# A change to a kernel

A Trainium2 kernel in raw Bass. Each change is traced through the code before it is run; then its result is given, and at the end why.

## The inputs

From the reference program:

~~~python
D_MODEL = 1024
BATCH = 1
SEQ = 256
DEPTH = 1
HEAD_DIM = 64
N_HEADS_A = D_MODEL // (2 * HEAD_DIM)
N_HEADS_B = D_MODEL // (2 * HEAD_DIM)
WIDTH_A = N_HEADS_A * HEAD_DIM
WIDTH_B = N_HEADS_B * HEAD_DIM
MIX_WIDTH = WIDTH_A + WIDTH_B
N_IDX_HEADS = 8
IDX_DIM = 64
TOPK_MAX = 256
D_FF = 2816
N_BUCKETS = 32
MAX_DISTANCE = 128
SPARSE_BLOCK = 32
SB_BLOCK = 128
N_SUBLAYERS = 3
N_MOD = 3 * N_SUBLAYERS
EPS = 1e-6
IN_SIZES = [WIDTH_A, WIDTH_A, WIDTH_A, N_IDX_HEADS * IDX_DIM, IDX_DIM, N_IDX_HEADS,
            WIDTH_B, WIDTH_B, WIDTH_B]
IN_COLS = sum(IN_SIZES)
IN_SPLITS = list(np.cumsum(IN_SIZES)[:-1])
DEPTH_2 = 2
N_A = DEPTH_2 // 2
N_B = DEPTH_2 - N_A
DIFF_HEADS = 8
DIFF_HEAD_DIM = 64
DIFF_V_DIM = 2 * DIFF_HEAD_DIM
DIFF_QK_WIDTH = DIFF_HEADS * 2 * DIFF_HEAD_DIM
DIFF_V_WIDTH = DIFF_HEADS * DIFF_V_DIM
MLA_HEADS = 8
MLA_NOPE = 128
MLA_ROPE = 64
MLA_V = 128
Q_LORA = 384
KV_LORA = 256
D_FF_2 = 4 * D_MODEL
ROPE_THETA = 10000.0
SUBLN_EPS = 1e-5
def setup_inputs(seed=0):
    out = dict(first_inputs(seed))
    for name, value in second_inputs(seed + 1).items():
        if name != "x":
            out[name + "_2"] = value
    return out
def setup_inputs(seed=0):
    import zlib
    import numpy as np
    out = dict(_drawn_inputs(seed))
    spreads = {}
    factors = {'g_out_b': 3.159,
     'attn_norm_g_2': 3.169,
     'lambda_q2_2': 8.0,
     'lambda_k2_2': 6.884,
     'subln_g_2': 4.569,
     'kv_in_norm_g_2': 8.0,
     'kv_norm_g_2': 8.0,
     'q_norm_g_2': 8.0,
     'mlp_norm_g_2': 2.743,
     'final_norm_g_2': 7.879,
     'lambda_q1_2': 6.194,
     'lambda_k1_2': 3.055}
    for name, (base, spread) in spreads.items():
        noise = np.random.default_rng([zlib.crc32(name.encode()), seed]).standard_normal(out[name].shape)
        drawn = base * np.exp(spread * noise) if base else spread * noise
        out[name] = __import__('jax').numpy.asarray(drawn.astype(out[name].dtype))
    for name, factor in factors.items():
        out[name] = (out[name] * factor).astype(out[name].dtype)
    return out
~~~

## The kernel

This version passes the check below. Parts that the changes do not touch are left out, as marked.

~~~python
from collections import Counter, namedtuple
from contextlib import ExitStack
import numpy as np
import concourse.bass as bass
from concourse import mybir
P = 128
D = 1024
T = 256
UW = 1024
CW = 2 * UW
NR = 5
NS = 5
# ... lines 13 to 26 left out
COLS = {}
# ... lines 28 to 30 left out
    COLS[_name] = _at
# ... lines 32 to 41 left out
LAST = 3
# ... lines 43 to 45 left out
        for _ in range(2):
# ... lines 47 to 89 left out
        self.at, self.free = at, []
class Places:
    def __init__(self, items):
        self.items, self.leaving = list(items), []
    def take(self):
        return self.items.pop(0)
    def give(self, place, *free):
        place.free = list(free)
# ... lines 98 to 107 left out
class Side:
    def __init__(self, width, gap=2, cost=0):
        self.width, self.gap, self.cost, self.now = width, gap, cost, 0
        self.waiting, self.active = [], []
    def add(self, part, when=lambda: True):
        self.waiting.append((part, when))
# ... lines 114 to 121 left out
    def begin(self):
        for n, (part, when) in enumerate(self.waiting):
# ... lines 124 to 130 left out
        for _ in range(2):
# ... lines 132 to 135 left out
    def step(self, begin=True):
# ... lines 137 to 139 left out
        at, part = self.active.pop(0)
# ... lines 141 to 146 left out
def schedule():
# ... lines 148 to 151 left out
    def add(kind, **fields):
        key = (kind, *fields)
        if key not in SHAPES:
            SHAPES[key] = namedtuple("Step", ("kind", *fields))
        steps.append(SHAPES[key](kind, *fields.values()))
    def tick(name, n=1):
        counts[name] += n
        return name, counts[name]
# ... lines 160 to 163 left out
    def latest(*tokens):
        best = {}
        for name, value in tokens:
            best[name] = max(value, best.get(name, 0))
        return list(best.items())
    banks = Places([Place(b) for b in range(4, 8)])
    fix = [Place(b) for b in range(4)]
    def open_fix():
        banks.items[:] = banks.items + fix
    def close_fix():
        for b in fix:
            banks.items.remove(b)
# ... lines 176 to 181 stand in the diff
            return
        pos["chunk"] += 1
        free = [t for u in (2 * (n - NR), 2 * (n - NR) + 1) for t in raw_free.get(u, [])]
        add("load", chunk=n, free=latest(*free))
    def feed(until=None, limit=100):
        while not hold and limit and pos["unit"] < (until or len(stream)):
            limit -= 1
            n, w = pos["unit"], pos["split"]
            kind, m = stream[n]
            if kind == "ada":
                k = ada_count[m]
                ada_count[m] += 1
                ada_done[m, k] = tick("ada")
                raw_free[n] = [ada_done[m, k]]
                add("ada", chunk=n // 2, side=n % 2, m=m, k=k)
            elif kind == "pad":
                raw_free[n] = []
            else:
                if w >= NS and w - NS not in released:
# ... lines 201 to 207 stand in the diff
                load_chunk()
    def one_unit():
        hold.clear()
        feed(limit=1)
        hold.append(0)
    def unit(name):
        feed()
        w = pos["used"]
        assert weights[w] == name and w < pos["split"], (weights[w], name)
        pos["used"] += 1
        return w
# ... lines 219 to 223 left out
    def block(b, at, w, parts, between=None):
        cuts = [range(8)] if between is None else [range(0, 4), range(4, 8)]
        for n, ks in enumerate(cuts):
            if n:
                between()
            add("block", b=b.at, free=b.free if n == 0 else [], at=at, w=w, parts=parts.name, tiles=[(k, k) for k in ks],
                ready=[parts.t[k] for k in ks], start=n == 0, stop=n == len(cuts) - 1,
                done="used" if n == len(cuts) - 1 else None)
        return release(w)
    def wide_block(b, w, parts, ks=range(8)):
        add("wide", b=b.at, free=b.free if ks[0] == 0 else [], w=w, ks=list(ks), ready=[parts.t[k] for k in ks],
            start=ks[0] == 0, stop=ks[-1] == 7, done="used" if ks[-1] == 7 else None)
    def last_units(names, meeting, cross, between=None):
        units, meets, done = [], [], [[None, None], [None, None]]
        order = [(n, 0, f) for n in range(LAST) for f in range(2)] + [(n, 1, f) for f in range(2) for n in range(LAST)]
        if not cross.halves:
            order = [(0, 0, 0), (0, 0, 1), (1, 0, 0), (1, 0, 1), (0, 1, 0), (2, 0, 0), (2, 0, 1), (1, 1, 0), (2, 1, 0),
                     (0, 1, 1), (1, 1, 1), (2, 1, 1)]
        for n, i, f in order:
# ... lines 243 to 247 left out
            act, ready = meets[n]
            ends = "used" if (i, f) == (1, 1) else "acc" if n == LAST - 1 else None
# ... lines 250 to 261 left out
    def rows_times(names, chunks, parts, beside=None, cross=None, between=None, lead=None):
# ... lines 263 to 266 left out
        done, start = [[None, None], [None, None]], 0
        def unit_half(n, w, i, act, ready):
            last = n == len(names) - 1
            for f in range(2):
                ends = "used" if (i, f) == (1, 1) else "acc" if last else None
# ... lines 272 to 297 left out
        for n in range(start, len(names)):
# ... lines 299 to 301 left out
            act, ready = pair(chunks[n])
# ... lines 303 to 315 left out
    def rstd(ssq, width, n, eps, after, eps_t=None):
# ... lines 317 to 319 left out
    def normed(src, dst, n, eps, after, eps_t=None):
# ... lines 321 to 329 left out
        return tick("dg")
    def turn(at, chunks, after):
        held = [banks.take() for _ in range(chunks)]
        tok = {}
        for i in range(2):
            for c in range(chunks):
# ... lines 336 to 344 stand in the diff
        return lo
    def part_scaled(held, outs):
        last = {}
        for step in range(len(held) + len(outs) - 1):
            for n, (parts, scale) in enumerate(outs):
                c = step - n
                if 0 <= c < len(held):
                    b, tk = held[c]
                    last[c] = chunk_parts(parts, c, b, last.get(c, tk), (scale[0], scale[1] + c), None, n == len(outs) - 1)
    def ada_columns(m, at, after=()):
        add("mod_add", m=m, at=at, ada=ada_done[m, 7], after=list(after))
        return tick("mod")
    def scale_columns(m, at, g, after=()):
# ... lines 358 to 368 left out
    def gate_back(k, slot, after=()):
        add("gate_back", k=k, slot=slot, sent=gate_sent[0], after=list(after))
        return f"gate{slot}", 16 * (1 + k // 2)
    class Crossing:
        halves = True
        def __init__(self, outs, slot=None, gate=None, table=None, factor=None):
# ... lines 375 to 424 left out
        def ends(self, i):
            self.r[i] = root(self.p[i], self.summed)
        def scale(self, i):
# ... lines 428 to 445 left out
        def split(self, i, *pairs):
# ... lines 447 to 454 left out
        def first(self, done):
# ... lines 456 to 494 left out
        def lead(self):
# ... lines 496 to 499 left out
            feed(limit=1)
            self.split(1, 1)
            if not self.free:
                self.split(0, 2, 3)
            self.split(1, 2, 3)
            feed()
    class Whole(Crossing):
        halves = False
        def part(self, i, f, tok):
            self.done.setdefault(i, {})[f] = tok
# ... lines 510 to 522 stand in the diff
            hold.clear()
            close_fix()
            feed(None, limit)
    class Ending(Crossing):
        def whole(self, i):
            for f in range(2):
# ... lines 529 to 534 left out
        def first(self, done):
# ... lines 536 to 548 left out
        free = hid["free"].pop(s)
# ... lines 550 to 557 left out
        hi, lo = tick("hhi"), tick("hlo")
# ... lines 559 to 568 left out
        free = hid["free"].pop(s)
# ... lines 570 to 579 left out
        hi, lo = tick("hhi"), tick("hlo")
# ... lines 581 to 583 left out
    def first_two(names, parts, lag):
        held, units = [banks.take(), banks.take()], [unit(n) for n in names]
# ... lines 586 to 590 left out
        return held, [release(w) for w in units]
    def rows_first(name, parts, lead):
        done, ts = rows_times([(name + "r", k) for k in range(8)], range(8), parts, lead=lead), []
# ... lines 594 to 611 left out
    def feed_forward(name, blocks, gated, parts, cross, extra=None, made=(), ahead=None, turned=None):
        now = dict(enumerate(made))
        hid["ring"] = 8 if gated else 5
        order = ffn_steps(blocks, len(made), 1 if gated else 2) if turned is None else ffn_steps(blocks, 4, 1, 2)
        for what, j in order[:-LAST]:
            if what == "pair" and j == 5 and turned is not None:
                now.update(turned())
            if what == "down":
                s, ready = now[j]
# ... lines 621 to 634 left out
            elif j not in now:
# ... lines 636 to 640 left out
                else:
                    held, ts = [], []
# ... lines 643 to 660 left out
    for _ in range(NR):
# ... lines 662 to 664 left out
    n1 = Chunks("n1")
    banks.items = [banks.items[n] for n in (3, 0, 1, 2)]
# ... lines 667 to 676 left out
    held = fix + [banks.take() for _ in range(4)]
    for b, names in zip(held[4:], ([], [("silu", 1)], [("silu", 2)], [])):
        b.free = names
# ... lines 680 to 682 left out
    for k in range(8):
# ... lines 684 to 690 left out
        hi, lo = tick("nhi"), tick("nlo" if lane == "dve" else "nlo_p")
        add("first_chunk", k=k, src=zs[k][0:2] if k == 0 else None, full=zs[k][3], cols=t_cols, z=tick("z0"), hi=hi, lane=lane)
        n1.t[k] = [hi, lo]
# ... lines 694 to 702 left out
        order = by_column[k]
# ... lines 704 to 752 left out
        for _ in range(4):
# ... lines 754 to 759 left out
        tk = tick("tab")
# ... lines 761 to 764 left out
        for _ in range(12):
# ... lines 766 to 779 left out
    cross = Crossing([(n1, ("mod", 16), ("mod", 24), lambda: latest(got["sh1"], got["sc1"]))], 0, lambda: got["g0"], "ln")
    feed_forward("ffn0_", DFF // P, True, n1, cross, during_ffn0, made, first_gates)
    rooms = Places([Place(n) for n in range(8)])
    side = Side(5)
# ... lines 784 to 789 left out
        tk = tick("pt")
# ... lines 791 to 799 left out
        tk = tick("pv")
# ... lines 801 to 804 left out
    def index_part():
        t_s = [[], []]
        for hh in range(8):
# ... lines 808 to 812 left out
            add("index", hh=hh, b=b.at, free=b.free, q=t_q[8 + hh // 2], ki=t_ki, full=tk, room=rl.at, room_free=rl.free, relu=t,
                was=list(t_s), wi=wi)
# ... lines 815 to 835 left out
        b, tk = banks.take(), tick("spl")
# ... lines 837 to 847 left out
        b, tk = times_v(pt, "va", 64, 64 * hh, [t, t_va])
# ... lines 849 to 854 left out
        b, tk = banks.take(), tick("stl")
# ... lines 856 to 860 left out
        b2, tk = banks.take(), tick("stc")
# ... lines 862 to 868 left out
        b, tk = times_v(lg, "vb", 64, 64 * hh, [t, t_vb])
# ... lines 870 to 873 left out
    done = rows_times([("in_v", k) for k in range(8)], range(8), n1, modulations, lead=cross.lead)
    t_slot = ("xg", counts["xg"])
    for r_ in rooms.items:
        r_.free = latest(*(t for k in range(8) for t in n1.t[k]))
# ... lines 878 to 886 left out
        tk = tick("acc") if i == 0 else ("used", w + 1)
# ... lines 888 to 923 left out
        side.add(stick_head(hh), lambda hh=hh: ripe(12 + hh // 2, 16 + hh // 2))
# ... lines 925 to 927 left out
        side.add(sparse_head(hh), lambda hh=hh: ripe(hh // 2, 4 + hh // 2) and sel_at and side.now >= sel_at[0] + 3)
# ... lines 929 to 932 left out
        tk = block(b, 0, unit(("in_t", j)), n1, side.nudge)
# ... lines 934 to 951 left out
    cross = Crossing([(n1, ("mod", 0), ("mod", 8), lambda: latest(got["sh2"], got["sc2"]))], 1, lambda: got["g1"], "silu")
# ... lines 953 to 958 left out
    cross = Crossing([(n1, ("cl", COLS["attn_g"]), None, list)], 0, lambda: got["g2"], "ln")
    feed_forward("ffn1_", DFF // P, True, n1, cross, modulations, (), other_gates, turned)
    n2 = Chunks("n2")
# ... lines 962 to 968 left out
        tk = tick("tabs")
# ... lines 970 to 977 left out
        at, t_tables = by
# ... lines 979 to 996 left out
    done = rows_times([("v", k) for k in range(8)], range(8), n1, during_v, lead=cross.lead)
# ... lines 998 to 1009 left out
    def diff_head(hh):
        parts, held = [], [banks.take(), banks.take()]
# ... lines 1012 to 1027 left out
        b, tk = times_v(pt, "vd", P, P * hh, [t, *t_vd])
# ... lines 1029 to 1038 left out
        tk = tick("dot")
# ... lines 1040 to 1042 left out
    side = Side(5)
# ... lines 1044 to 1049 left out
        side.add(diff_head(hh), lambda hh=hh: ripe(hh, 8 + hh) and (hh < 6 or len(halves) > 1))
# ... lines 1051 to 1064 left out
    while banks.leaving:
        side.step(False)
    cross = Whole([(n1, ("cl", COLS["mlp_g"]), None, list)])
    rows_times([("o_a", k) for k in range(8)], range(8), n2, None, cross, between_halves)
    cross.finish()
    def norms_later(cross):
        count = []
        def extra():
            count.append(0)
# ... lines 1074 to 1083 stand in the diff
    for i in range(2):
        e_, (v, t) = stat(), cross.v[i]
# ... lines 1086 to 1092 stand in the diff
            eps, t = eps_of[i]
            b = fix[widths_kv[name][3] + i]
            t = normed((b.at, 0), (i, at), width, eps, [acc_of[name, i]], t)
            b.free = [t]
            ts.append(t)
        return ts
    ckv, cq = Chunks("ckv"), Chunks("cq")
    for name, f, last in [("dkv", f, 1) for f in range(2)] + [("dq", f, 3) for f in range(4)]:
        w = unit((name, f))
        if (name, f) == ("dq", 2):
            hold.append(0)
        parts, per, width, at = widths_kv[name]
        for i in range(2):
            b = fix[at + i]
            ends = "used" if i else "acc" if f == last else None
            add("low", i=i, b=b.at, free=b.free if f == 0 else [], w=w, parts=parts.name, chunks=range(per * f, per * f + per),
                ready=[parts.t[per * f + k] for k in range(per)], width=width, start=f == 0, stop=f == last, done=ends)
            if ends:
# ... lines 1111 to 1121 stand in the diff
    tk = block(b, 0, unit(("dkr", 0)), n1)
    rope = roped(("kr", 0), False, b, tk, 1.0, by_r)
    next(rope)
    t_kn = {}
    for f in range(2):
        w = unit(("ukn", f))
        for g in range(2):
            b = banks.take()
            n = 4 * f + 2 * g
            ends = "used" if g else "acc"
# ... lines 1132 to 1140 left out
    feed(limit=1)
# ... lines 1142 to 1144 left out
    done = rows_times([("ukv", k) for k in range(2)], range(2), ckv)
# ... lines 1146 to 1153 left out
        b, tk = banks.take(), tick("ltl")
# ... lines 1155 to 1164 left out
        b, tk = banks.take(), tick("pv")
# ... lines 1166 to 1169 left out
    side = Side(5, 2, 0.8)
# ... lines 1171 to 1173 left out
        side.add(latent_head(hh), lambda hh=hh: hh in t_qn and ripe(8 + hh, hh // 2))
    units, pend = [], None
    for n, blk in enumerate(UQ_ORDER):
        if n == len(UQ_ORDER) - 3:
            banks.retire(fix)
        b = banks.take()
        for k in range(3):
            m = 3 * n + k
            if m % 8 == 0:
                units.append(unit(("uq", m // 8)))
            w = units[m // 8]
            ends = "used" if m % 8 == 7 or m == 35 else "blk" if k == 2 else None
            add("block", b=b.at, free=b.free if k == 0 else [], at=0, w=w, parts="cq", tiles=[(k, m % 8)], ready=[cq.t[k]],
# ... lines 1187 to 1193 stand in the diff
                if pend is not None and blk % 2 and blk < 8:
                    t_q[pend[0]], born[pend[0]] = next(pend[1]), side.now
                    pend = None
                side.nudge(0.72)
        if blk < 8:
            born[8 + blk], t_q[8 + blk] = side.now, None
            add("latent_q", blk=blk, b=b.at, full=tk)
            t_qn[blk] = t = tick("qna" if blk % 2 else "qnd")
            banks.give(b, t)
        else:
            rope = roped(("qr", blk - 8), True, b, tk, 192.0 ** -0.5, (None, None))
# ... lines 1205 to 1210 stand in the diff
    rows_times([("o_b", k) for k in range(8)], range(8), o2, None, cross, lambda: side.nudge(1.4))
    add("final_load", after=("ltl", counts["ltl"]))
    cross.finish()
    feed_forward("mlp1_", DFF2 // P, False, n1, Ending([], factor=cross), norms_later(cross))
    assert pos["used"] == len(weights), (pos, len(weights))
    return steps
SEMAPHORES = (
    "raw0", "raw1", "raw2", "raw3", "raw4", "crow", "columns", "x0", "x1", "const", "late", "rel", "rows_out", "table_in",
# ... lines 1219 to 1234 left out
    def wait_ge(self, name, value):
        if value > self.seen.get(name, 0):
            self.seen[name] = value
            self.e.wait_ge(self.sems[name], value)
    def room(self, free):
        for name, value in free:
            self.wait_ge(name, value)
class Tiles:
# ... lines 1243 to 1245 left out
        self.raw = sb("raw", [P, NR, CW])
        self.whi = sb("whi", [P, NS, UW], F32R)
        self.wlo = sb("wlo", [P, NS, UW], F32R)
        self.h = sb("h", [P, 2, D])
        self.tmp = sb("tmp", [P, 2, D])
        self.both = sb("both", [P, 2, 8, T], F32R)
# ... lines 1252 to 1263 left out
        self.cl = sb("cl", [P, NCOLS])
        self.mod = sb("mod", [P, 48])
        self.st = sb("st", [P, 400])
# ... lines 1267 to 1290 left out
        self.rows = self.arena[:, 10752:11776].rearrange("p (i w) -> p i w", i=2)
# ... lines 1292 to 1296 left out
    def bank(self, b):
        return self.pacc[:, b, :] if b < 4 else self.psum[b - 4][:, :]
    def const(self, name, rows=P):
# ... lines 1300 to 1306 left out
    def stat(self, at, n=1):
        return self.st[:, at:at + n]
    def factor(self, where):
# ... lines 1310 to 1312 left out
    def unit(self, w, a, b):
        return self.whi[:, w % NS, a:b], self.wlo[:, w % NS, a:b]
    def chunk(self, what, k):
# ... lines 1316 to 1332 left out
    def tokens(self, what, k, i):
        return tuple(a[:, i * P:(i + 1) * P] for a in self.chunk(what, k))
    def pair(self, what, g, i):
        hi, lo = {"n1": (self.nhi, self.nlo)}[what]
# ... lines 1337 to 1342 left out
def sync_program(nc, q, S, m, steps, d):
# ... lines 1344 to 1346 left out
    for st in steps:
        if st.kind == "load":
            q.room(st.free)
            n = st.chunk % NR
            e.dma_start(m.raw[:, n, :], d["stream"][st.chunk]).then_inc(S[f"raw{n}"], 16)
# ... lines 1352 to 1363 left out
def tensor_program(nc, q, S, m, steps):
    e = q.e
    ident, ones = m.const("ident"), m.const("ones")
    def mul(o, a, b, start=False, stop=False):
        return e.matmul(o, a, b, start=start, stop=stop)
    def thrice(o, a, b, start, stop):
        mul(o, a[0], b[0], start)
        mul(o, a[0], b[1])
        return mul(o, a[1], b[0], False, stop)
# ... lines 1373 to 1383 left out
    for st in steps:
        kind = st.kind
        if kind == "first_rows":
            for c in range(8):
                for i in range(2):
# ... lines 1389 to 1391 left out
                    if i:
                        t.then_inc(S["xt"], 1)
        elif kind == "first_blocks":
            x = m.chunk("n1", st.k)
            for four in range(4):
# ... lines 1397 to 1400 left out
                for n, ((a, c), (j, u)) in enumerate(passes):
                    w = st.units[u]
                    q.wait_ge(("hi", "lo")[a], w + 1)
                    q.wait_ge(*st.ready[c])
                    if st.k == 0:
                        q.room(st.free[j])
                    first = st.k == 0 and u == 0 and (a, c) == (0, 0)
# ... lines 1408 to 1410 left out
        elif kind == "first_last":
            x = m.chunk("n1", st.k)
            for u, w in enumerate(st.units):
                for a, c in ((0, 0), (1, 0), (0, 1)):
                    q.wait_ge(("hi", "lo")[a], w + 1)
                    q.wait_ge(*st.ready[c])
                    last = (a, c) == (0, 1)
# ... lines 1418 to 1450 left out
        elif kind == "passes":
            x, order = m.tokens(*st.act, st.i), ((0, 0), (0, 1), (1, 0)) if st.late_x else ((0, 0), (1, 0), (0, 1))
            for n, (a, b) in enumerate(order):
                q.wait_ge(*(st.lo if a else st.hi))
                q.wait_ge("lo" if b else "hi", st.w + 1)
                for f in range(2):
                    if n == 0:
                        q.room(st.free[f])
                    t = mul(m.bank(2 * st.i + f), x[a], m.unit(st.w, 512 * f, 512 * f + 512)[b], st.start and n == 0)
            if st.done:
                t.then_inc(S[st.done], 1)
        elif kind == "low":
            q.wait_ge("lo", st.w + 1)
            q.room(st.free)
            for n, k in enumerate(st.chunks):
                q.room(st.ready[n])
                t = thrice(m.bank(st.b)[:, 0:st.width], m.tokens(st.parts, k, st.i), m.unit(st.w, n * st.width, (n + 1) * st.width),
                           st.start and n == 0, st.stop and n == len(st.chunks) - 1)
            if st.done:
                t.then_inc(S[st.done], 1)
        elif kind == "latent_keys":
            q.wait_ge("lo", st.w + 1)
            q.room(st.free)
            q.room(st.ready)
            for c in range(2):
                for k in range(2):
                    tile = 4 * st.g + 2 * c + k
                    t = thrice(m.bank(st.b)[:, c * T:(c + 1) * T], m.unit(st.w, tile * P, tile * P + P), m.chunk("ckv", k), k == 0, k == 1)
# ... lines 1479 to 1486 left out
        elif kind == "turn":
            q.wait_ge(*st.after)
            q.room(st.free)
            e.transpose(m.bank(st.b)[:, st.i * P:(st.i + 1) * P], m.tmp[:, st.i, st.at:st.at + P], ident).then_inc(S["turn"], 1)
        elif kind == "x_turn":
            q.wait_ge(*st.after)
            q.room(st.free)
            rows = {"h": m.h, "tmp": m.tmp}[st.src]
            for c in range(2):
                k = 2 * st.g + c
                t = e.transpose(m.bank(st.b)[:, c * P:(c + 1) * P], rows[:, st.i, k * P:(k + 1) * P], ident)
            t.then_inc(S["xt"], 1)
# ... lines 1499 to 1505 stand in the diff
            q.room(st.bank)
            for i in range(2):
                q.wait_ge(*st.rows[i])
                for c in range(2):
                    j = 2 * st.n + c
                    t = e.transpose(m.bank(st.b)[:, c * T + i * P:c * T + i * P + P], m.rows[:, i, j * P:(j + 1) * P], ident)
# ... lines 1512 to 1626 left out
def scalar_program(nc, q, S, m, steps, d):
# ... lines 1628 to 1630 left out
    e.dma_start(m.cl[:, :], d["cols"]).then_inc(S["columns"], 16)
    e.preload_act_table(ACT.Silu)
    def copy(o, a, **how):
        return e.activation(o, a, ACT.Copy, **how)
    for st in steps:
        kind = st.kind
        if kind == "split":
            c = st.chunk
# ... lines 1639 to 1645 stand in the diff
                e.activation(m.silu_c[:, half(f)], m.bank(4 + f), ACT.Silu).then_inc(S["silu"], 1)
                if f == 0:
                    for i in range(2):
                        q.wait_ge(f"x{i}", 16)
                        e.activation(m.tmp[:, i, :], m.h[:, i, :], ACT.Square, accum_out=m.st[:, i:i + 1]).then_inc(S["hsq"], 1)
            q.wait_ge("const", 16)
            copy(m.identr[:, :], m.const("ident")).then_inc(S["idr"], 1)
        elif kind == "first_rows":
            q.wait_ge(*st.r_t)
            copy(m.tmp[:, 1, :], m.h[:, 1, :], scale=m.stat(st.r + 1)).then_inc(S["arow"], 1)
        elif kind == "columns":
            if st.k:
                k = st.k
                q.wait_ge("columns", 16)
                q.wait_ge(*st.shift)
                e.activation(m.mod[:, 8 + k:9 + k], m.adac[:, k:k + 1], ACT.Identity,
                             bias=m.factor(("cl", COLS["b_ada"] + k))).then_inc(S["cols"], 1)
                q.wait_ge("gain", 1)
                q.wait_ge(*st.scale)
                e.activation(m.mod[:, k:k + 1], m.adac[:, 8 + k:9 + k], ACT.Identity, bias=m.mod[:, 40 + k:41 + k],
                             scale=m.factor(("cl", COLS["g_pre"] + k))).then_inc(S["cols"], 1)
        elif kind == "first_chunk":
# ... lines 1668 to 1672 left out
            e.activation(z, src, ACT.Identity, bias=m.mod[:, 8 + k:9 + k], scale=m.mod[:, k:k + 1]).then_inc(S["z0"], 1)
            q.wait_ge(*st.z)
            copy(m.nhi[:, k, :], z).then_inc(S["nhi"], 1)
        elif kind == "rest_of_rows":
            for c in range(1, 8):
                q.wait_ge(*st.full[c])
                b, at = st.src[c]
                copy(m.zs[:, c, :], m.bank(b)[:, at:at + T]).then_inc(S["zrow"], 1)
# ... lines 1681 to 1684 left out
        elif kind == "hidden_square":
            q.wait_ge(*st.after)
            q.room(st.free)
            copy(m.sg[:, st.m, :], m.bank(st.b)[:, T:2 * T]).then_inc(S["lows"], 1)
        elif kind == "hidden_gated":
            q.wait_ge(*st.t_gate)
            q.room(st.free)
            copy(m.sg[:, st.m, :], m.bank(st.gate)[:, T:2 * T]).then_inc(S["lows"], 1)
            q.wait_ge(*st.t_up)
            copy(m.ul[:, st.m, :], m.bank(st.up)[:, T:2 * T]).then_inc(S["lows"], 1)
            q.wait_ge("sums", st.summed[1] - 1)
            e.activation(m.sg[:, st.m, :], m.sg[:, st.m, :], ACT.Silu).then_inc(S["sg"], 1)
        elif kind == "hidden_parts":
            q.wait_ge(*st.after)
            q.room(st.free)
            copy(m.chunk("hid", st.s)[0], m.hm[:, st.m, :]).then_inc(S["hhi"], 1)
        elif kind == "gated_rows":
            q.wait_ge(*st.gate_t)
            e.activation(m.rows[:, st.i, :], m.bank(st.gate), ACT.Silu).then_inc(S["rsilu"], 1)
        elif kind == "rows_turned":
            q.wait_ge(*st.full)
            q.room(st.free)
            hi = (m.hhi, m.mhi)[st.n]
            copy(hi[:, 0:2, :], m.bank(st.b).rearrange("p (c t) -> p c t", c=2)).then_inc(S["hhi"], 1)
        elif kind == "part":
            q.wait_ge(*st.after)
            if st.scale_t:
# ... lines 1712 to 1718 stand in the diff
            e.activation(m.tmp[:, i, at:at + st.n], m.bank(st.src[0])[:, 0:st.n], ACT.Square,
                         accum_out=m.stat(st.ssq)).then_inc(S["nsq"], 1)
        elif kind == "half_square":
            q.wait_ge(*st.after)
            e.activation(m.arena[:, st.junk:st.junk + 512], m.tmp[:, st.i, st.a:st.a + 512], ACT.Square,
# ... lines 1724 to 1749 left out
        elif kind == "write":
# ... lines 1751 to 1753 left out
            copy(a, a, scale=m.stat(st.r)).then_inc(S["wa"], 1)
# ... lines 1755 to 1770 left out
        elif kind == "masks":
            q.wait_ge("late", 16)
            for c in range(3):
                copy(m.causalr[:, c, :], m.const("causal"), scale=float(c != 1)).then_inc(S["masks"], 1)
                copy(m.strictr[:, c, :], m.const("strict"), scale=float(c != 1)).then_inc(S["masks"], 1)
        elif kind == "table_rows":
            q.wait_ge(*st.full)
            copy(m.wk[0:8, 6, :], m.bank(st.b)[0:8, 0:384]).then_inc(S["tabc"], 1)
# ... lines 1779 to 1784 left out
        elif kind == "table_flip":
            q.wait_ge(*st.full)
            copy(m.table[:, half(st.n)], m.bank(st.b)).then_inc(S["tabc"], 1)
        elif kind == "values":
            q.wait_ge(*st.a_t)
            copy(m.va[:, st.i, :], m.bank(st.a)).then_inc(S["va"], 1)
        elif kind == "index_keys":
            q.wait_ge(*st.full)
            q.wait_ge("columns", 16)
            copy(m.kiT, m.bank(st.b)[:, 0:T], scale=m.factor(("cl", COLS["kidx_g"]))).then_inc(S["ki"], 1)
        elif kind == "projected":
            q.wait_ge(*st.full)
            g, n, o = st.j // 4, st.j % 4, m.bank(st.b)[:, 0:T]
            if g == 1:
                copy(m.kaT[:, n, :], o).then_inc(S["qka"], 1)
            elif g == 3:
                copy(m.qbT[:, n, :], o, scale=0.125).then_inc(S["qka"], 1)
            else:
                to = {0: m.qaT, 2: m.qiT, 4: m.kbT}[g]
                q.wait_ge("zero", 2)
                copy(to[LOHI[0], 2 * n, :], o[LOHI[0], :], scale=0.125 if g == 0 else 1.0).then_inc(S["qka"], 1)
# ... lines 1806 to 1817 left out
        elif kind == "p_copy":
            q.wait_ge(*st.full)
            q.room(st.free)
            copy(m.wk[:, st.dst, :], m.bank(st.b)[:, 0:3 * P]).then_inc(S["ptc"], 1)
        elif kind == "stick":
# ... lines 1823 to 1827 left out
            e.activation(lg, lg, ACT.Exp, scale=-1.0).then_inc(S["sta"], 1)
            q.wait_ge("sta", n - 1)
            e.activation(lg, lg, ACT.Ln, bias=1.0).then_inc(S["sta"], 1)
        elif kind == "stick_sums":
            q.wait_ge(*st.full)
            copy(m.wk[:, st.room, :], m.bank(st.b)[:, 0:3 * P]).then_inc(S["stz"], 1)
# ... lines 1834 to 1837 left out
        elif kind == "stick_out":
            q.wait_ge(*st.full)
            a = 512 + 64 * st.hh
            copy(m.tmp[:, :, a:a + 64], m.bank(st.b)[:, 0:P].rearrange("p (i w) -> p i w", i=2)).then_inc(S["outb"], 1)
        elif kind == "rope":
            q.wait_ge(*st.full)
            q.room(st.x_free)
            copy(m.sg[:, st.x, :], m.bank(st.b)[:, 0:T], scale=st.s).then_inc(S["rpx"], 1)
# ... lines 1846 to 1848 left out
        elif kind == "diff_values":
            q.wait_ge(*st.r_t)
            q.wait_ge(*st.full[1])
            copy(m.vd[:, st.i, 512:1024], m.bank(2 * st.i + 1), scale=m.stat(st.r)).then_inc(S["vda"], 1)
# ... lines 1853 to 1858 left out
        elif kind == "key_copy":
            q.wait_ge(*st.full)
            copy(m.kn[:, st.n:st.n + 2, :], m.bank(st.b).rearrange("p (c t) -> p c t", c=2)).then_inc(S["kn"], 1)
        elif kind == "latent_values":
            q.wait_ge(*st.full[1])
            copy(m.vm[:, st.i, 512:1024], m.bank(2 * st.i + 1)).then_inc(S["vma"], 1)
        elif kind == "latent_q" and st.blk % 2:
            q.wait_ge(*st.full)
            copy(m.qn[:, st.blk, :], m.bank(st.b)[:, 0:T], scale=192.0 ** -0.5).then_inc(S["qna"], 1)
def vector_program(nc, q, S, m, steps):
    e = q.e
    ident = m.const("ident")
    def times(o, a, s):
        return e.tensor_scalar(o, a, s, None, ALU.mult)
    def low(o, a, hi):
        return e.tensor_tensor(o, a, hi.bitcast(F32), ALU.subtract)
    for st in steps:
        kind = st.kind
# ... lines 1877 to 1883 stand in the diff
            q.wait_ge("silu", 2)
            src = m.raw[:, c % NR, st.side * UW:(st.side + 1) * UW]
            e.scalar_tensor_tensor(src, src, 1.0, m.silu_c[:, :], ALU.mult, ALU.mult,
                                   accum_out=m.adac[:, k:k + 1]).then_inc(S["ada"], 1)
        elif kind == "rstd":
            q.wait_ge(*st.after)
            v, sums = m.stat(st.v, st.width), m.stat(st.ssq, st.width)
            if st.eps_t:
                q.wait_ge(*st.eps_t)
                e.scalar_tensor_tensor(v, sums, 1.0 / st.n, m.stat(st.eps), ALU.mult, ALU.add).then_inc(S["xv"], 1)
            else:
                e.tensor_scalar(v, sums, 1.0 / st.n, st.eps, ALU.mult, ALU.add).then_inc(S["xv"], 1)
        elif kind in ("root", "inverse"):
# ... lines 1897 to 1901 left out
        elif kind == "first_rows":
            q.wait_ge(*st.r_t)
            times(m.tmp[:, 0, :], m.h[:, 0, :], m.stat(st.r)).then_inc(S["xrow"], 1)
            q.wait_ge("columns", 16)
            b = COLS["b_ada"]
            e.scalar_tensor_tensor(m.mod[:, 40:48], m.cl[:, b + 8:b + 16], 1.0, m.cl[:, COLS["g_pre"]:COLS["g_pre"] + 8], ALU.add,
                                   ALU.mult).then_inc(S["gain"], 1)
        elif kind == "columns":
            if st.k == 0:
                q.wait_ge(*st.shift)
                e.tensor_tensor(m.mod[:, 8:9], m.adac[:, 0:1], m.cl[:, COLS["b_ada"]:COLS["b_ada"] + 1], ALU.add).then_inc(S["cols0"], 1)
                q.wait_ge(*st.scale)
                q.wait_ge("gain", 1)
                e.scalar_tensor_tensor(m.mod[:, 0:1], m.adac[:, 8:9], m.cl[:, COLS["g_pre"]:COLS["g_pre"] + 1], m.mod[:, 40:41],
                                       ALU.mult, ALU.add).then_inc(S["cols0"], 1)
        elif kind == "first_chunk":
            if st.lane == "dve":
                q.wait_ge(*st.hi)
                low(m.nlo[:, st.k, :], m.zs[:, st.k, :], m.nhi[:, st.k, :]).then_inc(S["nlo"], 1)
        elif kind == "hidden":
# ... lines 1922 to 1924 left out
            e.tensor_tensor(m.hm[:, st.m, :], m.sg[:, st.m, :], m.bank(b)[:, at:at + T], ALU.mult).then_inc(S["hm"], 1)
        elif kind == "hidden_square":
# ... lines 1927 to 1930 left out
            e.scalar_tensor_tensor(u, u, 0.0, u, ALU.max, ALU.mult).then_inc(S["hm"], 1)
        elif kind == "hidden_gated":
# ... lines 1933 to 1937 left out
            e.tensor_tensor(m.hm[:, st.m, :], m.sg[:, st.m, :], m.ul[:, st.m, :], ALU.mult).then_inc(S["hm"], 1)
        elif kind == "hidden_parts":
            q.wait_ge(*st.hi)
            hi, lo = m.chunk("hid", st.s)
            low(lo, m.hm[:, st.m, :], hi).then_inc(S["hlo"], 1)
        elif kind == "gated_rows":
            q.wait_ge(*st.silu)
            q.wait_ge(*st.up_t)
            rows = m.rows[:, st.i, :]
            e.tensor_tensor(rows, rows, m.bank(st.up), ALU.mult).then_inc(S["rgate"], 1)
        elif kind == "rows_turned":
            q.wait_ge(*st.hi)
            hi, lo = ((m.hhi, m.hlo), (m.mhi, m.mlo))[st.n]
            low(lo[:, 0:2, :], m.bank(st.b).rearrange("p (c t) -> p c t", c=2), hi[:, 0:2, :]).then_inc(S["hlo"], 1)
# ... lines 1952 to 1958 stand in the diff
                low(lo, o, hi).then_inc(S["plo"], 1)
        elif kind == "normed":
            q.wait_ge(*st.after)
            i, at = st.dst
            times(m.tmp[:, i, at:at + st.n], m.bank(st.src[0])[:, 0:st.n], m.stat(st.r)).then_inc(S["nrm"], 1)
        elif kind == "diagonal":
            q.wait_ge(*st.after)
            q.room(st.free)
            times(m.dg[:, st.i, :], ident, m.stat(st.r)).then_inc(S["dg"], 1)
        elif kind == "x_gated":
# ... lines 1969 to 1971 left out
            e.tensor_tensor(m.tmp[:, st.i, w], m.bank(2 * st.i + st.f), m.gates[:, st.slot, w], ALU.mult).then_inc(S["xg"], 1)
# ... lines 1973 to 1976 left out
        elif kind in ("x_scaled_add", "x_gated_add"):
# ... lines 1978 to 1981 left out
            e.scalar_tensor_tensor(o, a, m.stat(st.r), o, ALU.mult, ALU.add).then_inc(S["xnew"], 1)
# ... lines 1983 to 1986 left out
        elif kind == "x_split":
# ... lines 1988 to 1992 left out
            low(lo, z, hi).then_inc(S["xlo"], 1)
        elif kind == "final":
# ... lines 1995 to 1997 left out
            e.tensor_tensor(m.tmp[:, st.i, w], m.h[:, st.i, w], m.fg[:, w], ALU.mult).then_inc(S["fin"], 1)
# ... lines 1999 to 2003 left out
        elif kind == "mod_add":
# ... lines 2005 to 2007 left out
            e.tensor_tensor(m.mod[:, st.at:st.at + 8], m.adac[:, 8 * st.m:8 * st.m + 8], m.cl[:, b:b + 8], ALU.add).then_inc(S["mod"], 1)
        elif kind == "mod_gain":
            q.wait_ge(*st.after)
            o, g = m.mod[:, st.at:st.at + 8], COLS["g_pre"] + st.g
            e.scalar_tensor_tensor(o, o, 1.0, m.cl[:, g:g + 8], ALU.add, ALU.mult).then_inc(S["mod"], 1)
        elif kind == "gate_gain":
            q.wait_ge(*st.after)
            o, g = m.mod[:, 40:48], COLS["g_post"] + 8 * st.k
            e.scalar_tensor_tensor(o, o, st.factor, m.cl[:, g:g + 8], ALU.mult, ALU.mult).then_inc(S["mod"], 1)
# ... lines 2017 to 2034 left out
        elif kind == "index":
            q.wait_ge(*st.relu)
            q.wait_ge("wi", 2)
            for i in range(2):
# ... lines 2039 to 2043 left out
                e.scalar_tensor_tensor(o, m.wk[:, st.room, a:a + n], m.stat(c), base, ALU.mult, ALU.add).then_inc(S["score"], 1)
# ... lines 2045 to 2052 left out
        elif kind == "select":
            a, n = keys(st.i)
            q.room(st.score)
            e.tensor_scalar(m.selr[:, a:a + n], m.hm[:, st.i, 0:n], BETWEEN, NEG, ALU.is_ge, ALU.mult).then_inc(S["sel"], 1)
            q.wait_ge(*st.kept)
            ends = m.selr[:, a + n - P:a + n]
            e.tensor_tensor(ends, ends.bitcast(F32), m.const("causal"), ALU.min).then_inc(S["sel"], 1)
# ... lines 2060 to 2086 left out
        elif kind == "stick_sums":
            q.wait_ge(*st.copied)
            lg = m.wk[:, st.room, :]
            e.tensor_tensor(lg, lg, m.bank(st.b2)[:, 0:3 * P], ALU.subtract).then_inc(S["std"], 1)
        elif kind == "subln_gain":
            times(m.mod[:, 32:33], m.factor(("cl", COLS["subln_g"])), 1.0 - LAMBDA0).then_inc(S["g8"], 1)
        elif kind == "rope_tables":
            q.wait_ge(*st.full)
            for n, name in enumerate(("cos", "sin")):
                at = st.at + n * T
                e.tensor_tensor(m.arena[:, at:at + T], m.bank(st.b)[:, 0:T], m.const(name), ALU.mult).then_inc(S["tabd"], 1)
        elif kind == "rope_end":
# ... lines 2099 to 2103 left out
            e.tensor_tensor(o, m.bank(st.b)[:, T:2 * T], sine, ALU.mult).then_inc(S["rps"], 1)
# ... lines 2105 to 2111 left out
        elif kind == "lambda":
            q.wait_ge("lamrow", 16)
            l4, lp = m.lrow.rearrange("p (a d) -> p a d", a=4), m.arena[:, 10496:10624].rearrange("p (a d) -> p a d", a=2)
            e.tensor_tensor(lp, l4[:, 0:4:2, :], l4[:, 1:4:2, :], ALU.mult).then_inc(S["lam"], 1)
# ... lines 2116 to 2119 left out
            e.tensor_tensor(nl, m.stat(st.le + 1), m.stat(st.le), ALU.subtract).then_inc(S["lam"], 1)
            q.wait_ge("lam", 3)
            e.tensor_scalar(nl, nl, LAMBDA0, None, ALU.subtract).then_inc(S["lam"], 1)
# ... lines 2123 to 2147 left out
        elif kind == "eps":
            q.wait_ge(*st.after)
            e.tensor_scalar(m.stat(st.e), m.stat(st.v), EPS, None, ALU.mult).then_inc(S["eps"], 1)
# ... lines 2151 to 2164 left out
def gpsimd_program(nc, q, S, m, steps):
# ... lines 2166 to 2173 left out
    def power(r, v, width):
        ex = m.mod[:, 39:40] if width == 1 else m.mod[:, 39:40].to_broadcast([P, width])
        e.tensor_tensor(m.stat(r, width), m.stat(v, width), ex, ALU.pow).then_inc(S["xr"], 1)
    for st in steps:
        kind = st.kind
# ... lines 2179 to 2184 left out
        elif kind == "first_chunk":
            if st.lane == "pool":
                q.wait_ge(*st.hi)
                k = st.k
                e.tensor_tensor(m.nlo[:, k, :], m.zs[:, k, :], m.nhi[:, k, :].bitcast(F32), ALU.subtract).then_inc(S["nlo_p"], 1)
        elif kind == "masks":
            q.wait_ge("late", 16)
        elif kind == "rope":
# ... lines 2193 to 2196 left out
            e.tensor_tensor(m.hm[:, st.y, :], m.sg[:, st.x, :], m.rope_table(st.at, "cos"), ALU.mult).then_inc(S["rpy"], 1)
# ... lines 2198 to 2202 left out
        S = {name: ctx.enter_context(nc.semaphore("s_" + name)) for name in SEMAPHORES}
# ... lines 2204 to 2271 left out
    src["dkr"] = tiles_T(np.concatenate([w[:, 256:320], w[:, 256:320]], axis=1))
# ... lines 2273 to 2283 left out
    for n, (kind, j) in enumerate(plan):
# ... lines 2285 to 2330 left out
~~~

## The check

Each version is built for the chip and then run in the instruction-level simulator with its race detector on. The run must end, and the outputs must be finite and agree with the reference within bounds. A version can fail by a data race, a semaphore race, a deadlock, NaN or inf, wrong values, a read of memory that it has not written, or a refusal by the build. The simulator fills memory that was never written with NaN and refuses most reads of bytes that still belong to an earlier tile.

## Change 1, to the kernel above

~~~diff
--- before.py
+++ after.py
@@ -176,6 +176,14 @@
     pos = {"chunk": 0, "unit": 0, "used": 0, "split": 0}
     released, raw_free, hold = set(), {}, []
     ada_count, ada_done = Counter(), {}
+    def gains_of(kind, m):
+        if kind == "dkv":
+            return [(256 * k, 256, COLS["kv_in_g"] + 4 * m + k) for k in range(4)]
+        if kind == "dq":
+            return [(384 * k, 384, COLS["attn_g"] + 8 + 2 * m + k) for k in range(2)]
+        if kind == "dkr":
+            return [(P * k, P, COLS["kv_in_g"] + k) for k in range(8)]
+        return []
     def load_chunk():
         n = pos["chunk"]
         if 2 * n >= len(stream):
@@ -201,7 +209,7 @@
                     return
                 tick("hi")
                 raw_free[n] = [tick("lo")]
-                add("split", chunk=n // 2, side=n % 2, w=w)
+                add("split", chunk=n // 2, side=n % 2, w=w, gains=gains_of(kind, m))
                 pos["split"] += 1
             pos["unit"] += 1
             if n % 2:
@@ -336,9 +344,9 @@
                 add("turn", b=held[c].at, free=held[c].free, i=i, at=at + c * P, after=after[i])
                 tok[c] = tick("turn")
         return [(held[c], tok[c]) for c in range(chunks)]
-    def chunk_parts(parts, k, b, tk, s=None, s_t=None, give=True):
+    def chunk_parts(parts, k, b, tk, s=None, s_t=None, give=True, at=0):
         hi, lo = tick("phi"), tick("plo")
-        add("part", parts=parts.name, k=k, b=b.at, after=tk, scale=s, scale_t=s_t, hi=hi)
+        add("part", parts=parts.name, k=k, b=b.at, at=at, after=tk, scale=s, scale_t=s_t, hi=hi)
         if give:
             banks.give(b, lo)
         parts.t[k] = [lo]
@@ -510,13 +518,25 @@
             self.update(i, f)
         def second(self, done):
             pass
-        def finish(self, first=False, limit=100):
+        def finish_pairs(self, limit):
+            held, tok = [banks.take() for _ in range(4)], {}
+            for i, c in ([(0, c) for c in range(7)] + [(1, c) for c in range(4)] + [(0, 7)] +
+                         [(1, c) for c in range(4, 8)]):
+                add("w_turn", b=held[c // 2].at, at=c % 2 * T, free=held[c // 2].free, i=i, c=c, after=self.rows[i][c // 4])
+                if i:
+                    tok[c] = tick("xt")
+            (parts, _, _, _), = self.outs
+            for c in range(8):
+                chunk_parts(parts, c, held[c // 2], tok[c | 1], give=c % 2, at=c % 2 * T)
+            hold.clear()
+            feed(None, limit)
+        def finish(self, limit=100):
             four = [banks.take() for _ in range(4)]
-            held = fix[0:2] + four + fix[2:4] if first else four + fix
+            held = four + fix
             tok = {}
             for i, c in ([(0, c) for c in range(7)] + [(1, c) for c in range(4)] + [(0, 7)] +
                          [(1, c) for c in range(4, 8)]):
-                add("w_turn", b=held[c].at, free=held[c].free, i=i, c=c, after=self.rows[i][c // 4])
+                add("w_turn", b=held[c].at, at=0, free=held[c].free, i=i, c=c, after=self.rows[i][c // 4])
                 if i:
                     tok[c] = tick("xt")
             part_scaled([(b, tok[c]) for c, b in enumerate(held)], [(parts, scale) for parts, scale, _, _ in self.outs])
@@ -1074,10 +1094,9 @@
             if len(count) == 8:
                 cross.norms(False)
         return extra
-    cross, was = Whole([(n1, ("cl", COLS["kv_in_g"]), None, list), (n2, ("cl", COLS["attn_g"] + 8), None, list)],
-                       factor=cross), cross
+    cross, was = Whole([(n1, None, None, list)], factor=cross), cross
     feed_forward("mlp0_", DFF2 // P, False, n1, cross, norms_later(was))
-    cross.finish(True, 2)
+    cross.finish_pairs(2)
     cross.norms()
     t_diag = diagonals_of(cross)
     eps_of = []
@@ -1086,7 +1105,7 @@
         add("eps", e=e_, v=v, after=t)
         eps_of.append((e_, tick("eps")))
     feed()
-    widths_kv, acc_of = {"dkv": (n1, 4, T, 0), "dq": (n2, 2, 384, 2)}, {}
+    widths_kv, acc_of = {"dkv": (n1, 4, T, 0), "dq": (n1, 2, 384, 2)}, {}
     def low_norm(name, width, at):
         ts = []
         for i in range(2):
@@ -1111,11 +1130,11 @@
                 acc_of[name, i] = release(w) if i else tick("acc")
         if (name, f) == ("dq", 3):
             part_scaled(turn(0, 2, t_ckv), [(ckv, ("cl", COLS["kv_g"]))])
+        if (name, f) == ("dkv", 1):
+            t_ckv = low_norm("dkv", T, 0)
         feed()
         if (name, f) == ("dq", 1):
             by_r = scaled_tables(t_diag, 11264)
-        if (name, f) == ("dkv", 1):
-            t_ckv = low_norm("dkv", T, 0)
     t_cq = low_norm("dq", 384, 512)
     one_unit()
     b = banks.take()
@@ -1187,7 +1206,6 @@
                 start=k == 0, stop=k == 2, done=ends)
             if ends == "used":
                 tk = release(w)
-                feed()
             elif ends:
                 tk = tick("blk")
             if k == 1:
@@ -1205,6 +1223,7 @@
             next(rope)
             pend = (blk - 8, rope)
         side.nudge(0.36)
+        feed()
     while banks.leaving:
         side.step(False)
     cross = Whole([(n1, ("cl", COLS["mlp_g"] + 8), None, list)])
@@ -1499,7 +1518,8 @@
         elif kind == "w_turn":
             q.wait_ge(*st.after)
             q.room(st.free)
-            t = e.transpose(m.bank(st.b)[:, st.i * P:(st.i + 1) * P], m.h[:, st.i, st.c * P:(st.c + 1) * P], ident)
+            o = m.bank(st.b)[:, st.at + st.i * P:st.at + (st.i + 1) * P]
+            t = e.transpose(o, m.h[:, st.i, st.c * P:(st.c + 1) * P], ident)
             if st.i:
                 t.then_inc(S["xt"], 1)
         elif kind == "rows_turned":
@@ -1639,7 +1659,14 @@
             q.wait_ge(f"raw{c % NR}", 16 * (c // NR + 1))
             if st.w >= NS:
                 q.wait_ge("used", st.w - NS + 1)
-            copy(m.whi[:, st.w % NS, :], m.raw[:, c % NR, st.side * UW:(st.side + 1) * UW]).then_inc(S["hi"], 1)
+            hi, raw = m.whi[:, st.w % NS, :], m.raw[:, c % NR, st.side * UW:(st.side + 1) * UW]
+            if st.gains:
+                q.wait_ge("columns", 16)
+                for at, n, g in st.gains:
+                    t = copy(hi[:, at:at + n], raw[:, at:at + n], scale=m.cl[:, g:g + 1])
+                t.then_inc(S["hi"], 1)
+            else:
+                copy(hi, raw).then_inc(S["hi"], 1)
         elif kind == "opening":
             for f in range(2):
                 q.wait_ge("acc", f + 1)
@@ -1712,7 +1739,7 @@
                 q.wait_ge(*st.scale_t)
             hi = m.chunk(st.parts, st.k)[0]
             how = {"scale": m.factor(st.scale)} if st.scale else {}
-            copy(hi, m.bank(st.b)[:, 0:T], **how).then_inc(S["phi"], 1)
+            copy(hi, m.bank(st.b)[:, st.at:st.at + T], **how).then_inc(S["phi"], 1)
         elif kind == "normed_sq":
             q.room(st.after)
             i, at = st.dst
@@ -1877,7 +1904,14 @@
         if kind == "split":
             q.wait_ge("hi", st.w + 1)
             c, s = st.chunk, st.w % NS
-            low(m.wlo[:, s, :], m.raw[:, c % NR, st.side * UW:(st.side + 1) * UW], m.whi[:, s, :]).then_inc(S["lo"], 1)
+            hi, lo, raw = m.whi[:, s, :], m.wlo[:, s, :], m.raw[:, c % NR, st.side * UW:(st.side + 1) * UW]
+            if st.gains:
+                for at, n, g in st.gains:
+                    t = e.scalar_tensor_tensor(lo[:, at:at + n], raw[:, at:at + n], m.cl[:, g:g + 1], hi[:, at:at + n].bitcast(F32),
+                                               ALU.mult, ALU.subtract)
+                t.then_inc(S["lo"], 1)
+            else:
+                low(lo, raw, hi).then_inc(S["lo"], 1)
         elif kind == "ada":
             c, k = st.chunk, 8 * st.m + st.k
             q.wait_ge(f"raw{c % NR}", 16 * (c // NR + 1))
@@ -1952,7 +1986,7 @@
         elif kind == "part":
             q.wait_ge(*st.hi)
             hi, lo = m.chunk(st.parts, st.k)
-            o = m.bank(st.b)[:, 0:T]
+            o = m.bank(st.b)[:, st.at:st.at + T]
             if st.scale:
                 e.scalar_tensor_tensor(lo, o, m.factor(st.scale), hi.bitcast(F32), ALU.mult, ALU.subtract).then_inc(S["plo"], 1)
             else:
~~~

### Trace

1. Hunks in order.
- `gains_of`: per-unit lists of (column, width, `cl` column) for `dkv`, `dq`, `dkr`; the `split` step gains a field `gains`.
- `chunk_parts`/`part`: new `at`, an offset within the PSUM bank.
- `finish_pairs`: eight transposed chunks go into four banks, two per bank. `finish` loses `first`.
- The `Whole` before `mlp0_` writes `n1` only, unscaled; `dq` now reads `n1`.
- `low_norm("dkv")` moves ahead of `feed()`.
- `feed()` runs every `UQ_ORDER` trip instead of only after a release.
- `w_turn`, `split` on ScalarE and VectorE, and `part` on both engines use the new offsets and gains.

2. Does the gain folding cover what the matmuls read? `low` reads `m.unit(st.w, n * st.width, (n + 1) * st.width)`. For `dkv`, width 256 with four chunks covers columns 0 to 1023; unit 1, k=0 takes gain `kv_in_g + 4`, matching chunk 4. For `dq`, width 384 with two chunks covers 0 to 767; unit 3, k=1 takes `attn_g + 8 + 7`. Columns 768 to 1023 are no longer written, but no `dq` read reaches them. For `dkr`, `tiles=[(k, k)...]` pairs eight tiles of 128 with eight gains. The former scales `kv_in_g` and `attn_g + 8` are the ones folded in, so the algebra agrees.

3. Who wrote `m.cl` before its new reads? ScalarE issues `e.dma_start(m.cl[:, :], d["cols"]).then_inc(S["columns"], 16)` and the new branch waits `"columns", 16`. VectorE has no such wait of its own, but waits `hi >= st.w + 1`, which the ScalarE copy posts after that wait. The chain closes it.

4. Does one `hi` increment per unit still hold? Only the last of 4, 2 or 8 copies carries `then_inc`, matching one `tick("hi")`; `lo` is alike. The copies write disjoint slices. The Trainium skill gives the ScalarE and VectorE queues as strict FIFO, with VectorE not overlapping an op past the drain unless released; it warns about reading a previous op's output without a semaphore, and none of these copies reads its neighbour's output. The reader is behind the last increment. Slot reuse stays behind the `used` wait before the first copy, and `raw` is freed by `lo`.

5. Are the operands legal? The VectorE `scalar_tensor_tensor` takes `raw` and bitcast `hi`, both SBUF from partition 0, plus a [P, 1] scalar. Same quadrant, so no hang clause applies.

6. `finish_pairs`, transposes. `held[c // 2]` and `c % 2 * T` put chunk 0 at columns 0 to 255 and chunk 1 at 256 to 511, which is 2 KiB, exactly one bank. Bank 0 receives (0,0), (0,1), (1,0), (1,1); bank 3 ends with (1,7). Each chunk waits on `tok[c | 1]`, so chunk 0 waits for (1,1) and chunk 6 for (1,7). PE completes in order, so no TensorE write to a bank remains when its readers start. Transposes overwrite, so cleared bits do no harm.

7. `finish_pairs`, the readers. Calls run c = 0, 1, 2, ... with `after` equal to `tok[1], tok[1], tok[3], tok[3], ...`. ScalarE's program is: wait `xt` for `tok[1]`, `copy(hi, m.bank(st.b)[:, st.at:st.at + T])` for chunk 0, increment `phi`; then for chunk 1 the same wait, already satisfied, and a copy from the same bank at offset 256. VectorE waits `phi` for chunk 0 and then issues `low` reading `m.bank(st.b)[:, 0:256]`.
Question: what keeps ScalarE's chunk 1 read away from VectorE's chunk 0 read? Both become ready when chunk 0's `phi` posts. ScalarE does not wait for `plo`, and no other printed line stands between two `part` steps of one bank. VectorE waits only for chunk 0's `phi`. Both engines then read the same bank, all four quadrants, at disjoint columns.

8. Are two reads a conflict? The Trainium skill's PSUM page says that ScalarE read with VectorE read on one bank and quadrant raises `PSUM_COLLISION`, disjoint columns included, and that the two must be ordered by bank and quadrant. The old path had that order: each chunk had a bank of its own, and `part_scaled` passed `last.get(c, tk)` as the second output's `after`, where `chunk_parts` does `return lo`, so a bank's second ScalarE read waited for the first VectorE read. The new loop drops the returned `lo`. The same pattern repeats for chunks 2/3, 4/5 and 6/7.

9. Is the bank freed correctly? `give=c % 2` gives it after chunk 1's `plo`; VectorE has by then finished chunk 0, and ScalarE both copies. This part closes.

10. Are `fix` banks left consistent? The new path neither takes nor gives `fix`, and drops `close_fix`, which removed given `fix` places. `low` waits on each `fix` place's own `free`. The lines that set it after `mlp0_` are left out; the old `held[c].free` for `fix` relied on the same setting.

11. `n1` life: `dkv`, `dq` and `dkr` all read `n1`, and `dkr` already read it last, so its lifetime does not grow. `n2` is not rewritten in this span and no remaining printed reader there uses it.

12. The feeds. `low_norm("dkv")` still follows its `acc` and `release` tokens. The extra `feed()` calls are guarded by `w - NS not in released`, so no split is placed ahead of the release it waits for; no cycle follows.

13. Weighing. Folding, semaphore counts, offsets and feeding all hold. The unordered ScalarE and VectorE reads of one bank in step 7 occur right after chunk 0's `phi`, on both engines' natural schedule, four times. What remains uncertain is whether the detector counts read against read; the skill page counts it as an error, and the earlier code ordered it. The forecast is a bank conflict.

Verdict before the run: it fails with a data race (chance of passing: 32 in 100).

### Result

The version failed with a data race.

~~~text
PsumBankConflict: PSUM bank conflict (core 0): DVE READ(ps6) and the earlier Activation READ(ps6) both use PSUM bank 2, partitions 0-31, and nothing orders them: the earlier instruction is Activation instruction #810 and engine DVE is only synchronized with Activation instructions through #809.
Prior Instruction I-9103 : ACT Activation out=[dt.float32r@both_set+256:[[4096, 128], [1, 256]]] in=[dt.float32@ps6_set+256:[[512, 128], [1, 256]], 0, 1, 0] func=ActivationFunctionType.Copy  update:S[s_phi]++1
Current Instruction I-11683 : DVE TensorTensor wait:S[s_phi]>=25 out=[dt.float32r@both_set+2048:[[4096, 128], [1, 256]]] in=[dt.float32@ps6_set:[[512, 128], [1, 256]], dt.float32@both_set:[[4096, 128], [1, 256]]] op=AluOpType.subtract  update:S[s_plo]++1
~~~

## Trying a fix

Steps 7 and 8 found this fault. Activation's read at `ps6_set+256` is the odd chunk; DVE's at `ps6_set`, released by `s_phi>=25`, is the even one. `finish_pairs` must pass the even chunk's returned `plo` token to the odd chunk, for all four pairs.

~~~diff
--- before.py
+++ after.py
@@ -528,5 +528,6 @@
             (parts, _, _, _), = self.outs
             for c in range(8):
-                chunk_parts(parts, c, held[c // 2], tok[c | 1], give=c % 2, at=c % 2 * T)
+                after = lo if c % 2 else tok[c | 1]
+                lo = chunk_parts(parts, c, held[c // 2], after, give=c % 2, at=c % 2 * T)
             hold.clear()
             feed(None, limit)
~~~

ScalarE's odd copy now waits until VectorE has finished the even chunk, and VectorE's odd read already waits for that copy's `phi`. The even `plo` implies its `phi`, hence `tok[c | 1]`, so the transposes stay covered. No count changes and the wait points to an earlier step, so no cycle arises. The risk left is a fault hidden later, in the gain folding, the `fix` banks or the moved feeds. Chance of passing: 86 in 100.

The patched version passed the check.

The pass confirms that passing the even chunk's `plo` to the odd chunk cures the fault; the patched version was not run on a chip. ScalarE's odd copy can no longer overlap VectorE's even subtraction in the same bank; the rest of the change stays. The gain folding, the `n1` reuse and the feeds passed together, and no run tested one alone.

## Why change 1 failed

The rule that decides the case, stated by the Trainium skill's PSUM page, is that two engines' accesses are ordered by bank and quadrant, reads included. Before the change each chunk had a bank of its own, and `last.get(c, tk)` carried a bank's `lo` to its next ScalarE read.

A chip is at risk too: the page measured ScalarE read with VectorE read, disjoint columns included, raising `PSUM_COLLISION`, with colliding readers mostly getting wrong data. This kernel on a chip: not run.

The trace in hindsight. The forecast was right, and by the real cause. Step 7 decided it, and step 8 names rightly what protected the earlier kernel. Step 3's remark that VectorE has no `columns` wait of its own holds only for the `split` branch, since `first_rows` in `vector_program` also waits `"columns", 16`; its conclusion stands.

The result settles step 13's doubt whether the detector counts read against read: it does. The same pattern in chunks 2/3, 4/5 and 6/7 follows from the loop but was not reported. Step 10 rested on left-out lines for the `fix` places' `free`. The patched version keeps the gain folding, the `n1` reuse and the extra `feed()` as the change wrote them, so its pass covers them together, though not one by one.

To carry over. When a change packs two chunks into one PSUM bank, check that any two accesses by different engines, reads or writes, to the two halves in one quadrant are ordered, as ScalarE's read of one half and VectorE's read of the other had to be here. Disjoint columns and read-only access give no protection.
